# A change to a kernel

A Trainium2 kernel in Tile. Each change is traced through the code before it is run; then its result is given, and at the end why.

## The inputs

From the reference program:

~~~python
D_MODEL = 1024
BATCH = 1
SEQ = 256
DEPTH = 2
GRID_W = 64
MEM_LEN = 256
HEAD_DIM = 64
Q_BLOCK = 128
ROPE_THETA = 10000.0
LN_EPS = 1e-5
RMS_EPS = 1e-6
NA_HEADS = 4
NA_ROWS = 8
NA_COLS = 16
GQA_HEADS = 8
GQA_KV_HEADS = 2
GQA_GROUP = GQA_HEADS // GQA_KV_HEADS
MLA_HEADS = 4
MLA_Q_RANK = 256
MLA_KV_RANK = 128
MLA_NOPE = 64
MLA_ROPE = 32
MLA_V = 64
N_BRANCH = 3
A_WIDTH = NA_HEADS * HEAD_DIM
B_WIDTH = GQA_HEADS * HEAD_DIM
C_WIDTH = MLA_HEADS * MLA_V
IN_SPLITS = (A_WIDTH, A_WIDTH, A_WIDTH,
             B_WIDTH, GQA_KV_HEADS * HEAD_DIM, GQA_KV_HEADS * HEAD_DIM,
             MLA_Q_RANK, MLA_KV_RANK, MLA_ROPE,
             N_BRANCH * D_MODEL)
IN_COLS = sum(IN_SPLITS)
MEM_HEADS = 4
MEM_HEAD_DIM = D_MODEL // MEM_HEADS
D_FF = ((8 * D_MODEL // 3 + 127) // 128) * 128
N_EXPERTS = 8
TOP_K = 2
N_DENSE = (DEPTH + 1) // 2
N_MOE = DEPTH // 2
ALPHA = (2 * DEPTH) ** 0.25
BETA = (8 * DEPTH) ** -0.25
ROT_DIM = HEAD_DIM // 4
ROPE_THETA_2 = 500000.0
def setup_inputs(seed=0):
    out = dict(first_inputs(seed))
    for name, value in second_inputs(seed + 1).items():
        if name != "x":
            out[name + "_2"] = value
    return out
def setup_inputs(seed=0):
    import zlib
    import numpy as np
    out = dict(_drawn_inputs(seed))
    spreads = {}
    factors = {'na_rpb': 2.678,
     'gqa_q_norm': 7.368,
     'gqa_k_norm': 7.962,
     'mla_q_norm': 4.23,
     'mla_kv_norm': 3.431,
     'qk_norm_g_2': 3.703,
     'diff_subln_g_2': 4.268}
    for name, (base, spread) in spreads.items():
        noise = np.random.default_rng([zlib.crc32(name.encode()), seed]).standard_normal(out[name].shape)
        drawn = base * np.exp(spread * noise) if base else spread * noise
        out[name] = jnp.asarray(drawn.astype(out[name].dtype))
    for name, factor in factors.items():
        out[name] = (out[name] * factor).astype(out[name].dtype)
    return out
~~~

## The kernel

This version passes the check below. Parts that the changes do not touch are left out, as marked.

~~~python
import math
from contextlib import ExitStack, nullcontext
import numpy as np
import concourse.bass as bass
import concourse.tile as tile
from concourse import mybir
from concourse.masks import make_identity
from concourse._compat import with_exitstack
F32 = mybir.dt.float32
F32R = mybir.dt.float32r
BF16 = mybir.dt.bfloat16
I32 = mybir.dt.int32
# ... lines 13 to 16 left out
P = 128
D = 1024
S = 256
KC = D // P
DEPTH = 2
DFF = 2816
FC = DFF // P
NEXP = 8
ALPHA = (2 * DEPTH) ** 0.25
LN_EPS = 1e-5
RMS_EPS = 1e-6
NEG = -1.0e30
GONE = -3.0e38
SLOTS = 128
RAW_BUFS = 7
SPLIT_BUFS = 8
TAIL = 8
AHEAD = 4
LEAD = 30
# ... lines 36 to 43 stand in the diff
    out = []
    rest = value
    for _ in range(parts):
        m, e = math.frexp(rest)
        part = math.ldexp(round(math.ldexp(m, bits)), e - bits)
        out.append(part)
        rest -= part
    return out
class _Net:
    def __init__(self, ctx, tc, d, out):
        self.tc, self.nc, self.d, self.out = tc, tc.nc, d, out
        pool = lambda n, b, **k: ctx.enter_context(tc.tile_pool(name=n, bufs=b, **k))
        self.wp = pool("wp", SPLIT_BUFS)
        self.tp = pool("tp", 2)
# ... lines 58 to 70 stand in the diff
        self.ident = c.tile([P, P], F32, name="ident")
        make_identity(nc, self.ident)
        self.identb = c.tile([P, P], BF16, name="identb")
        nc.vector.tensor_copy(self.identb, self.ident)
    def const(self, name, shape, src):
        t = self.cp.tile([P] + list(shape), F32, name=name)
        self.nc.sync.dma_start(t, src)
        return t
    def load_consts(self):
        d, c, nc = self.d, self.cp, self.nc
        self.rope_b = self.const("rope_b", [2, 128], d["c_rope_b"].rearrange("(t p) c -> p t c", p=P))
        self.rope_c = self.const("rope_c", [2, 64], d["c_rope_c"].rearrange("(t p) c -> p t c", p=P))
        self.namask = self.const("namask", [64], d["c_namask"])
        self.flipm = self.const("flipm", [P], d["c_flip"])
        self.causal = self.const("causal", [P], d["c_causal"])
        self.row = self.const("row", [264], d["c_row"][0].partition_broadcast(P))
# ... lines 87 to 90 left out
    def ptile(self):
        return self.pp.tile([P, 640], F32, tag="p", name="p")
    def qtile(self):
        return self.qp.tile([P, 512], F32, tag="q", name="q")
    def mm(self):
        return self.pmm.tile([P, 512], F32, tag="mm", name="mm")
    def ps_s(self):
        return self.psS.tile([P, 512], F32, tag="S", name="pS")
    def ps_t(self):
        return self.psT.tile([P, 512], F32, tag="T", name="pT")
    def new_x(self):
        return (self.tp.tile([P, KC, S], F32R, tag="Th", name="Th"),
                self.tp.tile([P, KC, S], F32R, tag="Tl", name="Tl"))
    def big(self, dt=F32):
        return (self.cp.tile([P, 6144], dt, tag="G", name="G"), self.cp.tile([P, 5952], dt, tag="Z", name="Z"))
    def copy(self, out, in_):
        self.flip ^= 1
        if self.flip:
            self.nc.scalar.copy(out, in_)
        else:
            self.nc.vector.tensor_copy(out, in_)
    def unit(self, *pieces):
        n = sum(p.shape[2] for p in pieces)
        cuts = [sum(q.shape[2] for q in pieces[:i]) for i in range(len(pieces))]
        return self.split_unit(pieces[0].shape[1], n,
                               [(slice(None), slice(o, o + p.shape[2]), p) for o, p in zip(cuts, pieces)])
    def unit_rows(self, pieces):
        a = sum(p.shape[1] for p in pieces)
        cuts = [sum(q.shape[1] for q in pieces[:i]) for i in range(len(pieces))]
# ... lines 120 to 131 stand in the diff
                nc.vector.tensor_sub(lo, raw, hi.bitcast(F32))
        return hi, lo
    def behind_chain(self):
        if not self.chain:
            return nullcontext()
        self.ahead += 1
        return self.tc.issue_after(self.chain[0 if self.ahead <= AHEAD else -1][1])
    def mm3(self, ps, a, b, first, last):
        mm = self.nc.tensor.matmul
        mm(ps, a[0], b[0], start=first, stop=False)
        mm(ps, a[0], b[1], start=False, stop=False)
        mm(ps, a[1], b[0], start=False, stop=last)
    def proj(self, X, W, pieces, evac, toks=2):
        n = sum(b - a for a, b in pieces)
        per = 2 if n > 256 else 4
        units = [self.unit(*[W[k * P:(k + per) * P, a:b].rearrange("(k p) n -> p k n", p=P) for a, b in pieces])
                 for k in range(0, KC, per)]
        for t in range(toks):
            ps = self.mm()[:, :n]
            for k in range(KC):
                u = units[k // per]
                self.mm3(ps, (X[0][:, k, t * P:(t + 1) * P], X[1][:, k, t * P:(t + 1) * P]),
                         (u[0][:, k % per], u[1][:, k % per]), k == 0, k == KC - 1)
            evac(t, ps)
    def proj_t(self, X, W, c0, evac):
        us = [self.unit(W[k * P:(k + 4) * P, c0:c0 + 256].rearrange("(k p) n -> p k n", p=P)) for k in (0, 4)]
        ps = self.mm().rearrange("p (j s) -> p j s", j=2)
        for j in range(2):
            for k in range(KC):
                u, kk = us[k // 4], k % 4
                self.mm3(ps[:, j], (u[0][:, kk, j * P:(j + 1) * P], u[1][:, kk, j * P:(j + 1) * P]),
                         (X[0][:, k], X[1][:, k]), k == 0, k == KC - 1)
        evac(ps)
    def proj_acc(self, lhs, W, kc, fin):
        tail = min(TAIL, kc)
        self.chain, self.ahead = [], 0
        acc = [[self.ps_s(), self.ps_s()], None]
        acc[1] = [self.mm(), self.mm()]
        def step(u, k, t):
            a = lhs(k, t)
            for half in range(2):
                cs = slice(half * 512, (half + 1) * 512)
                self.mm3(acc[t][half], a, (u[0][:, 0, cs], u[1][:, 0, cs]), k == 0, k == kc - 1)
        def get(k):
            return self.unit(W[k * P:(k + 1) * P].rearrange("(k p) n -> p k n", p=P))
# ... lines 177 to 185 left out
    def split_out(self, ps, hi, lo, scale=None):
        nc = self.nc
        if scale is None:
            a = nc.scalar.copy(hi, ps)
            b = nc.vector.tensor_sub(lo, ps, hi.bitcast(F32))
        else:
            a = nc.scalar.activation(hi, ps, AF.Copy, scale=scale)
            b = nc.vector.scalar_tensor_tensor(lo, ps, scale, hi.bitcast(F32), ALU.mult, ALU.subtract)
        return a.ins, b.ins
    def transpose_split(self, srcs, hi, lo, scale=None):
        ps = self.ps_t()
        n = len(srcs)
        for j, s in enumerate(srcs):
            self.nc.tensor.transpose(ps[:, j * P:(j + 1) * P], s, self.ident)
        return self.split_out(ps[:, :n * P].rearrange("p (n s) -> p n s", n=n), hi, lo, scale)
    def to_x(self, src, t, X, scale=None):
        for g in range(2):
            sl = (slice(None), slice(4 * g, 4 * g + 4), slice(t * P, (t + 1) * P))
            last = self.transpose_split([src[:, (4 * g + j) * P:(4 * g + j + 1) * P] for j in range(4)],
                                        X[0][sl], X[1][sl], scale)
        return last
    def rsqrt(self, v, n):
# ... lines 208 to 210 left out
        nc.vector.tensor_scalar(y.bitcast(I32), y.bitcast(I32), -1, 0x5F3759DF, ALU.mult, ALU.add)
        nc.vector.tensor_scalar(m, v, -0.5, None, ALU.mult)
        for _ in range(3):
            if n == 1:
                nc.vector.scalar_tensor_tensor(t, y, m, y, ALU.mult, ALU.mult)
# ... lines 216 to 218 left out
            nc.vector.scalar_tensor_tensor(y, t, 1.5, y, ALU.add, ALU.mult)
        return y
    def bcast_row(self, src):
        t = self.gp.tile([P, D], F32, tag="gb", name="gb")
        self.nc.sync.dma_start(t, src.partition_broadcast(P))
        return t
    def layer_norm(self, halves, dst, g, b, sums):
        nc = self.nc
        nmu, ss, v = self.small(1), self.small(2), self.small(1)
        nc.vector.tensor_scalar(nmu, sums[:, 0:1], sums[:, 1:2], -1.0 / D, ALU.add, ALU.mult)
        for i in range(2):
            nc.scalar.activation(self.ptile()[:, :512], halves[i], AF.Square, bias=nmu, accum_out=ss[:, i:i + 1])
        for i in range(2):
            s = slice(i * 512, (i + 1) * 512)
            nc.vector.scalar_tensor_tensor(dst[:, s], halves[i], nmu, g[:, s], ALU.add, ALU.mult)
        nc.vector.tensor_scalar(v, ss[:, 0:1], ss[:, 1:2], 1.0 / D, ALU.add, ALU.mult)
        nc.vector.tensor_scalar(v, v, LN_EPS, None, ALU.add)
        r = self.rsqrt(v, 1)
        for i in range(2):
            s = slice(i * 512, (i + 1) * 512)
            nc.vector.scalar_tensor_tensor(dst[:, s], dst[:, s], r, b[:, s], ALU.mult, ALU.add)
    def post_norm(self, g, b, X):
        nc = self.nc
        def fin(t, acc):
            x = self.h[:, t]
            parts, sums = [], self.small(2)
            for i in range(2):
                s = slice(i * 512, (i + 1) * 512)
                parts.append(self.ptile()[:, :512])
                nc.vector.scalar_tensor_tensor(parts[i], x[:, s], ALPHA, acc[i], ALU.mult, ALU.add,
                                               accum_out=sums[:, i:i + 1])
            self.layer_norm(parts, x, g, b, sums)
            self.chain.append(self.to_x(x, t, X))
        return fin
    def rms_to_x(self, t, g, X):
# ... lines 254 to 256 left out
        for i in range(2):
            nc.scalar.activation(self.ptile()[:, :512], x[:, i * 512:(i + 1) * 512], AF.Square,
                                 scale=1.0 / 32.0, accum_out=ss[:, i:i + 1])
        nc.vector.scalar_tensor_tensor(v, ss[:, 0:1], RMS_EPS, ss[:, 1:2], ALU.add, ALU.add)
        r = self.rsqrt(v, 1)
        for i in range(2):
            xn = self.ptile()[:, :512]
            s = slice(i * 512, (i + 1) * 512)
            nc.vector.scalar_tensor_tensor(xn, x[:, s], r, g[:, s], ALU.mult, ALU.mult)
            sl = (slice(None), slice(4 * i, 4 * i + 4), slice(t * P, (t + 1) * P))
            last = self.transpose_split([xn[:, j * P:(j + 1) * P] for j in range(4)], X[0][sl], X[1][sl])
# ... lines 268 to 297 left out
    def probs_t(self, prob, causal):
        nc = self.nc
        ps = self.ps_t()
        if causal:
            blocks = [(0, 0), (0, 1), (1, 1)]
            src = [0, P, 2 * P]
        else:
            blocks = [(0, 0), (0, 1), (1, 0), (1, 1)]
            src = [0, 2 * P, P, 3 * P]
# ... lines 307 to 312 left out
    def pv(self, yps, pt, v, causal):
        mm = self.nc.tensor.matmul
# ... lines 315 to 319 left out
    def interleave(self, starts, fillers, first=0):
        fillers = list(fillers)
        for f in fillers[:first]:
            f()
        fillers = fillers[first:]
        done, finish = 0, None
        for i, s in enumerate(starts):
            nxt = s()
            upto = (i + 1) * len(fillers) // len(starts)
            for f in fillers[done:upto]:
                f()
            done = upto
            if finish:
                finish()
            finish = nxt
        finish()
    def attend_pair(self, heads, Y, chunk, causal, bias=None, add=None):
# ... lines 337 to 339 left out
        for j, (q, k, v) in enumerate(heads):
# ... lines 341 to 354 left out
            src = sc[:, :n]
            if add is not None:
                nc.vector.tensor_add(prob, src, add)
                src = prob
# ... lines 359 to 361 left out
        def finish():
            pts = [self.probs_t(prob, causal) for prob in probs]
            yps = self.ps_t()[:, :S]
# ... lines 365 to 368 left out
    def mixer1(self, l, X):
        nc, d = self.nc, self.d
        W = d["w_in"][l]
        G, Z = self.big()
# ... lines 373 to 377 left out
        qC = self.gp.tile([P, 4, S], F32, tag="gb", name="qC")
        kC = self.gp.tile([P, 4, S], F32, tag="gb", name="kC")
        gates = G.rearrange("p (c s) -> p c s", s=S)
        Y = self.new_x()
        gain = self.bp.tile([P, 640], F32, tag="gain", name="gain", bufs=1)
        tab = self.bp.tile([P, 2, 2, 128], F32, tag="tab", name="tab", bufs=1)
# ... lines 384 to 404 left out
        for t in range(2):
# ... lines 406 to 417 left out
            sl = (slice(None), slice(5, 8), slice(t * P, (t + 1) * P))
            self.transpose_split([stg[:, j * P:(j + 1) * P] for j in range(3)], Y[0][sl], Y[1][sl])
        zchunk(512, 1024)
        for i in range(2):
            self.proj_t(X, W, 256 * i,
                        lambda ps, i=i: nc.scalar.activation(qkA[:, 2 * i:2 * i + 2], ps, AF.Copy,
                                                             scale=1.0 if i else 0.125))
# ... lines 425 to 450 left out
        for t in range(2):
# ... lines 452 to 461 left out
            for i, (h0, nh) in enumerate(((0, 8), (8, 2))):
                hs = slice(h0, h0 + nh)
# ... lines 464 to 467 left out
            for kv in range(2):
                hs = slice(4 * kv, 4 * kv + 4)
# ... lines 470 to 498 left out
        def gate(j):
            self.proj_t(X, W, 1952 + 256 * j,
                        lambda ps: nc.scalar.activation(gates[:, 2 * j:2 * j + 2], ps, AF.Tanh, scale=0.5))
        order = [(pair_a, 0), (pair_a, 1), (pair_c, 0), (pair_c, 1)] + [(pair_b, c) for c in range(4)]
        self.interleave([lambda f=f, c=c: f(c) for f, c in order], [lambda j=j: gate(j) for j in range(12)], FIRST_1)
# ... lines 504 to 518 left out
        ps = self.ps_t()
# ... lines 520 to 526 left out
    def na_bias(self, l, h, t):
# ... lines 528 to 530 left out
        base = (l * 4 + h) * 15 * 127
        for r2 in range(2):
            r = 2 * t + r2
            src = bass.AP(rp.tensor, base + (7 - r) * 127, [[1, 64], [127, 4], [1, 64]])
# ... lines 535 to 537 left out
    def merge(self, Y, branches, gates):
# ... lines 539 to 541 left out
        for c in range(4):
            cs = slice(256 * c, 256 * c + 256)
# ... lines 544 to 565 left out
    def out_proj(self, X, W, fin):
        self.proj_acc(self.lhs_of(X), W, KC, fin)
    def mem_prep(self):
        G = self.cp.tile([P, 6144], F32R, tag="G", name="G")
        M = tuple(G[:, o:o + 2048].rearrange("p (k s) -> p k s", k=KC) for o in (0, 2048))
        for t in range(2):
            for g in range(2):
                raw = self.ptile()[:, :512]
                self.nc.sync.dma_start(raw, self.d["mem"][0, t * P:(t + 1) * P, g * 512:(g + 1) * 512])
                sl = (slice(None), slice(4 * g, 4 * g + 4), slice(t * P, (t + 1) * P))
                self.transpose_split([raw[:, j * P:(j + 1) * P] for j in range(4)], M[0][sl], M[1][sl])
        return M
    def mem_kv(self, l, M):
        d = self.d
        Z = self.cp.tile([P, 5952], F32, tag="Z", name="Z")
        self.kM = Z[:, 0:2048].rearrange("p (k s) -> p k s", k=KC)
        self.vM = Z[:, 2048:4096].rearrange("p (t c) -> p t c", t=2)
        W = d["mem_wkv"][l]
        for u in range(4):
            self.proj_t(M, W, 256 * u, lambda ps, u=u: self.copy(self.kM[:, 2 * u:2 * u + 2], ps))
        for u in range(2):
            self.proj(M, W, [(1024 + 512 * u, 1536 + 512 * u)],
                      lambda t, ps, u=u: self.copy(self.vM[:, t, 512 * u:512 * u + 512], ps))
    def mem_attn(self, l, X):
        nc, d = self.nc, self.d
        Y = self.new_x()
        off = [0, S, 2 * S]
        qs = [self.gp.tile([P, 4, S], F32, tag="gb", name="qM") for _ in range(2)]
        for h in range(4):
            dst = qs[h // 2][:, 2 * (h % 2):2 * (h % 2) + 2]
            self.proj_t(X, d["mem_wq"][l], 256 * h,
                        lambda ps, dst=dst: nc.scalar.activation(dst, ps, AF.Copy, scale=1.0 / 16.0))
        for h in range(4):
            qM = qs[h // 2][:, 2 * (h % 2):2 * (h % 2) + 2]
            sc = self.ps_s()
            for t in range(2):
                for c in range(2):
                    nc.tensor.matmul(sc[:, t * S:(t + 1) * S], qM[:, c, t * P:(t + 1) * P],
                                     self.kM[:, 2 * h + c], start=c == 0, stop=c == 1)
            prob = self.ptile()[:, :512]
# ... lines 606 to 608 left out
            yps = self.ps_t().rearrange("p (c s) -> p c s", c=2)
            for c in range(2):
                co = h * 256 + c * P
                self.pv(yps[:, c], pt, lambda kc, co=co: self.vM[:, kc, co:co + P], False)
            self.split_out(yps, Y[0][:, 2 * h:2 * h + 2], Y[1][:, 2 * h:2 * h + 2])
        return Y
    def swiglu_act(self, pa, pg, th, s):
        nc = self.nc
        nc.vector.scalar_tensor_tensor(th, th, 1.0, pa, ALU.add, ALU.mult)
        nc.vector.scalar_tensor_tensor(s, th, 0.5, pg, ALU.mult, ALU.mult)
    def ffn(self, X, wa, wg, wd, fin):
        nc = self.nc
        hi, lo = (a[:, :FC * S].rearrange("p (k s) -> p k s", k=FC) for a in self.big(F32R))
        keep = {}
        def on_a(t, ps):
            th = self.ptile()[:, :512]
            nc.scalar.activation(th, ps.rearrange("p j s -> p (j s)") if t is None else ps, AF.Tanh, scale=0.5)
            keep[t] = (ps, th)
        for c0 in range(0, T_FROM, 512):
            def on_g(t, ps, c0=c0):
                pa, th = keep[t]
                s = self.ptile()[:, :512]
                self.swiglu_act(pa, ps, th, s)
                sl = (slice(None), slice(c0 // P, c0 // P + 4), slice(t * P, (t + 1) * P))
                self.transpose_split([s[:, j * P:(j + 1) * P] for j in range(4)], hi[sl], lo[sl])
            self.proj(X, wa, [(c0, c0 + 512)], on_a)
            self.proj(X, wg, [(c0, c0 + 512)], on_g)
        for c0 in range(T_FROM, DFF, 256):
            def on_g_t(ps, ks=slice(c0 // P, c0 // P + 2)):
                pa, th = keep[None]
                s = self.ptile()[:, :512].rearrange("p (j s) -> p j s", j=2)
                self.swiglu_act(pa, ps, th.rearrange("p (j s) -> p j s", j=2), s)
                self.split_out(s, hi[:, ks], lo[:, ks])
            self.proj_t(X, wa, c0, lambda ps: on_a(None, ps))
            self.proj_t(X, wg, c0, on_g_t)
        self.proj_acc(self.lhs_of((hi, lo)), wd, FC, fin)
    def route(self, X):
        nc, d = self.nc, self.d
        area = self.bp.tile([P, 512], F32, tag="tab", name="routing", bufs=1)
        sel, gate, pos = (area[:, o:o + 16].rearrange("p (t e) -> p t e", t=2) for o in (0, 16, 32))
        rt = area[:, 64:128].rearrange("p (k e) -> p k e", k=KC)
# ... lines 650 to 654 left out
        selb = self.sp.tile([P, 2, NEXP], BF16, tag="rp", name="selb", bufs=4)
        rw = self.sp.tile([P, 2, KC, NEXP], F32R, tag="rp", name="rw", bufs=4)
        nc.scalar.copy(rw[:, 0], rt)
        nc.vector.tensor_sub(rw[:, 1], rt, rw[:, 0].bitcast(F32))
        for t in range(2):
            tok = slice(t * P, (t + 1) * P)
            ps = self.mm()
            for k in range(KC):
                self.mm3(ps[:NEXP, :P], (rw[:, 0, k], rw[:, 1, k]), (X[0][:, k, tok], X[1][:, k, tok]),
                         k == 0, k == KC - 1)
            lt = area[:NEXP, 256 + P * t:256 + P * t + P]
            nc.vector.tensor_copy(lt, ps[:NEXP, :P])
            pt = self.ps_t()
            nc.tensor.transpose(pt[:, :NEXP], lt, self.ident[:NEXP, :NEXP])
            lg, m8, two, work, nm, ex, sm, rc = (self.small(8) for _ in range(8))
            nc.vector.memset(two, -3.2e38)
            nc.vector.tensor_copy(lg, pt[:, :NEXP])
# ... lines 672 to 675 left out
            nc.vector.tensor_scalar(sel[:, t], work, -2.0e38, None, ALU.is_lt)
            nc.vector.tensor_scalar(nm[:, 0:1], m8[:, 0:1], -1.0, None, ALU.mult)
            nc.scalar.activation(ex, lg, AF.Exp, bias=nm[:, 0:1])
            nc.vector.scalar_tensor_tensor(ex, ex, 1.0, sel[:, t], ALU.mult, ALU.mult, accum_out=sm[:, 0:1])
            nc.vector.reciprocal(rc[:, 0:1], sm[:, 0:1])
            nc.vector.tensor_scalar(gate[:, t], ex, rc[:, 0:1], None, ALU.mult)
        ps = self.mm()
        mm = nc.tensor.matmul
        mm(ps[:, 0:8], trib[:, 0], selb[:, 0], start=True, stop=True)
        mm(ps[:, 8:16], trib[:, 0], selb[:, 1], start=True, stop=False)
        mm(ps[:, 8:16], trib[:, 1], selb[:, 0], start=False, stop=True)
        mm(ps[:, 16:24], trib[:, 1], selb[:, 0], start=True, stop=False)
        mm(ps[:, 16:24], trib[:, 1], selb[:, 1], start=False, stop=True)
        nc.vector.tensor_copy(pos, ps[:, 0:16].rearrange("p (t e) -> p t e", t=2))
        most = self.small(1)
        mosti = self.sp.tile([P, 1], I32, tag="mosti", name="mosti", bufs=1)
        nc.vector.tensor_reduce(most, ps[:, 16:24], AX.X, ALU.max)
        nc.vector.tensor_copy(mosti, most)
        return sel, gate, pos, mosti
    def moe(self, X):
        nc = self.nc
        route = self.route(X)
        hs = [a.rearrange("p k s -> p (k s)").rearrange("p (t c) -> p t c", t=2) for a in self.new_x()]
        for t in range(2):
            nc.scalar.copy(hs[0][:, t], self.h[:, t])
# ... lines 701 to 725 stand in the diff
            for j in range(2):
                k = 2 * g + j
                for t in range(2):
                    for part in range(2):
                        mm(ps[:, j], hs[part][:, t, k * P:(k + 1) * P], place[:, t].rearrange("p e s -> p (e s)"),
                           start=t == 0 and part == 0, stop=t == 1 and part == 1)
            self.split_out(ps, xg[0][:, 2 * g:2 * g + 2], xg[1][:, 2 * g:2 * g + 2])
        back = self.qp.tile([P, 2, 2, P], F32R, tag="q", name="back")
        ps = self.ps_t().rearrange("p (e t s) -> p e t s", e=2, t=2)
        for t in range(2):
# ... lines 736 to 744 stand in the diff
        hi, lo = (a[:, o:o + FC * P].rearrange("p (k s) -> p k s", k=FC) for a in mids)
        wgu = d["moe_w_gu"][0, e]
        wd = d["moe_w_down"][0, e]
        for c0, c1 in FF_CHUNKS:
            n = c1 - c0
            keep = []
            def on_a(t, ps):
                th = self.ptile()[:, :n]
                nc.scalar.activation(th, ps, AF.Tanh, scale=0.5)
                keep.append((ps, th))
            def on_g(t, ps):
                pa, th = keep[0]
                s = self.ptile()[:, :n]
                self.swiglu_act(pa, ps, th, s)
                self.transpose_split([s[:, j * P:(j + 1) * P] for j in range(n // P)],
                                     hi[:, c0 // P:c1 // P], lo[:, c0 // P:c1 // P])
            self.proj(X, wgu, [(c0, c1)], on_a, toks=1)
            self.proj(X, wgu, [(DFF + c0, DFF + c1)], on_g, toks=1)
        yps = [self.ps_s(), self.ps_s()]
        for k in range(FC):
            u = self.unit(wd[k * P:(k + 1) * P].rearrange("(k p) n -> p k n", p=P))
# ... lines 766 to 771 stand in the diff
            self.split_out(yps[hf], yh[:, cs], yl[:, cs])
        for t in range(2):
            for hf in range(2):
                cs = slice(hf * 512, (hf + 1) * 512)
                ps = self.ps_t()
                nc.tensor.matmul(ps, back[:, t], yh[:, cs], start=True, stop=False)
# ... lines 778 to 783 stand in the diff
        posf = self.bp.tile([P, 2, 1], F32, tag="posf", name="posf", bufs=1)
        nc.sync.dma_start(posi, d["positions_2"][0].rearrange("(t p) -> p t", p=P))
        nc.vector.tensor_copy(posf.rearrange("p t o -> p (t o)"), posi)
        self.cs2 = self.cp.tile([P, 2, 2, 8], F32, name="cs2")
        r = self.small(16).rearrange("p (t c) -> p t c", t=2)
        k = self.small(16).rearrange("p (t c) -> p t c", t=2)
        nc.vector.tensor_mul(r, posf.to_broadcast([P, 2, 8]), self.row[:, None, 0:8].to_broadcast([P, 2, 8]))
        two_pi = 2.0 * math.pi
        magic = 1.5 * 2.0 ** 23
        for period in (two_pi * 512.0, two_pi):
            nc.vector.tensor_scalar(k, r, 1.0 / period, None, ALU.mult)
            nc.vector.tensor_scalar(k, k, magic, None, ALU.add)
            nc.vector.tensor_scalar(k, k, magic, None, ALU.subtract)
            for part in _split_const(period, TWO_PI_PARTS_BITS, 4):
                nc.vector.scalar_tensor_tensor(r, k, -part, r, ALU.mult, ALU.add)
# ... lines 799 to 801 left out
        nc.vector.scalar_tensor_tensor(k, r, -1.0, r, ALU.mult, ALU.max)
        nc.vector.tensor_scalar(k, k, -1.0, math.pi / 2.0, ALU.mult, ALU.add)
        nc.scalar.activation(self.cs2[:, :, 0], k, AF.Sin)
    def rms_heads(self, x, nh, gains):
        nc = self.nc
        n = nh * 64
        sq = self.ptile()[:, :n]
# ... lines 809 to 811 left out
        nc.vector.tensor_scalar(v, ss, 1.0 / 64.0, RMS_EPS, ALU.mult, ALU.add)
# ... lines 813 to 829 left out
    def heads_t(self, stg, dst, nq):
        nc = self.nc
        ps = self.ps_t()
        for j in range(4):
            nc.tensor.transpose(ps[:, j * P:(j + 1) * P], stg[:, j * P:(j + 1) * P], self.ident)
        v = ps.rearrange("p (j s) -> p j s", j=4)
        if nq:
            nc.scalar.activation(dst[:, :nq], v[:, :nq], AF.Copy, scale=0.125)
        if nq < 4:
            self.copy(dst[:, nq:], v[:, nq:])
    def mixer2(self, l, X):
        nc, d = self.nc, self.d
        W = d["w_in_2"][l]
        G, Z = self.big()
        gates = G.rearrange("p (c s) -> p c s", s=S)
# ... lines 845 to 852 left out
        qC = self.gp.tile([P, 4, S], F32, tag="gb", name="qC")
        kC = self.gp.tile([P, 4, S], F32, tag="gb", name="kC")
        Y = self.new_x()
        lam_init = 0.8 - 0.6 * math.exp(-0.3 * l)
        gain = self.bp.tile([P, 640], F32, tag="gain", name="gain", bufs=1)
# ... lines 858 to 861 left out
        nc.vector.tensor_scalar(sub, sub, 1.0 - lam_init, None, ALU.mult)
        lp = self.bp.tile([P, 256], F32, tag="tab", name="lp", bufs=1)
# ... lines 864 to 871 left out
        wis = [self.sp.tile([P, 8], F32, tag="wi", name="wi", bufs=2) for _ in range(2)]
        def on_a(t, ps):
            stg = self.ptile()
            sv = stg[:, :512].rearrange("p (h c) -> p h c", h=8)
            nc.scalar.copy(stg[:, :320], ps[:, :320])
            nc.scalar.copy(stg[:, 320:384], ps[:, 384:448])
            nc.scalar.copy(vA[:, t], ps[:, 320:384])
            nc.scalar.activation(wis[t], ps[:, 448:456], AF.Copy, scale=512.0 ** -0.5)
# ... lines 880 to 884 left out
        def on_qi(t, ps):
            stg = self.ptile()[:, :512]
            nc.scalar.copy(stg, ps)
            self.rope2(stg.rearrange("p (h c) -> p h c", h=8), 8, t)
            self.heads_t(stg, qI[:, :, t * P:(t + 1) * P], 0)
        def on_qkb(t, ps):
            stg = self.ptile()[:, :512]
            sv = stg.rearrange("p (h c) -> p h c", h=8)
            nc.scalar.copy(stg, ps)
            self.rms_heads(sv, 8, [(0, 4, gq[2]), (4, 4, gq[3])])
            self.rope2(sv, 8, t)
            self.heads_t(stg, qkB[:, :, t * P:(t + 1) * P], 2)
        def on_c(dst, g, nq):
            def f(t, ps):
                stg = self.ptile()[:, :512]
                sv = stg.rearrange("p (h c) -> p h c", h=8)
                nc.scalar.copy(stg, ps)
                self.rms_heads(sv, 8, [(0, 8, g)])
# ... lines 903 to 912 stand in the diff
            acc = isc[:, off[t]:off[t + 1]]
            for h in range(8):
                b = 64 * (h % 2)
                ki = qkA[b:b + 64, 3 - h % 2, :nk]
                sc = self.ps_s()[:, :nk]
                nc.tensor.matmul(sc, qI[b:b + 64, h // 2, t * P:(t + 1) * P], ki, start=True, stop=True)
                rl = self.ptile()[:, :nk]
                nc.scalar.activation(rl, sc, AF.Relu)
                if h == 0:
                    nc.vector.tensor_scalar(acc, rl, wis[t][:, 0:1], None, ALU.mult)
                else:
                    nc.vector.scalar_tensor_tensor(acc, rl, wis[t][:, h:h + 1], acc, ALU.mult, ALU.add)
            dg = isc[:, off[t + 1] - P:off[t + 1]]
            nc.vector.tensor_add(dg, dg, self.causal)
            wk = work[:, off[t]:off[t + 1]]
            for i in range(8):
                m8 = self.small(8)
                src = acc if i == 0 else wk
                nc.vector.max(m8, src)
                nc.vector.match_replace(wk, m8, src, GONE)
# ... lines 933 to 940 stand in the diff
        def pair_b(c):
            heads = []
            for j in range(2):
                b = slice(64 * j, 64 * j + 64)
                vo = 64 * (2 * c + j)
                heads.append((toks(qkB[b, c]), qkB[b, 2 + c], lambda kc, vo=vo: vB[:, kc, vo:vo + 64]))
            return self.attend_pair(heads, Y, 2 + c, True)
        def pair_a(c):
            heads = []
            for j in range(2):
# ... lines 951 to 965 stand in the diff
                              (2, [((w1,), 1, i, 4 + i) for i in range(4)]),
                              (0, [((w0,), 0, i, i) for i in range(2)])], gates)
    def diff_head(self, h, qC, kC, vC, nlam, outs):
        nc = self.nc
        mm = nc.tensor.matmul
        off = [0, P, P + S]
        probs, rcs = [], []
        for c in range(2):
            b = slice(64 * c, 64 * c + 64)
            sc = self.ps_s()
            for t in range(2):
                nk = P * (t + 1)
                mm(sc[:, off[t]:off[t + 1]], qC[b, h, t * P:(t + 1) * P], kC[b, h, :nk], start=True, stop=False)
                mm(sc[:, off[t + 1] - P:off[t + 1]], self.identb, self.causb, start=False, stop=True)
            pr = self.ptile()[:, :384]
            rcs.append(self.softmax_head(sc[:, :384], pr, off, True))
            probs.append(pr)
        nr = self.small(2)
        nc.vector.tensor_scalar(nr, rcs[1], nlam, None, ALU.mult)
        self.divide(probs[0], rcs[0], off)
        for t in range(2):
            s = slice(off[t], off[t + 1])
            nc.vector.scalar_tensor_tensor(probs[0][:, s], probs[1][:, s], nr[:, t:t + 1], probs[0][:, s],
                                           ALU.mult, ALU.add)
        def finish():
            pt = self.probs_t(probs[0], True)
            hs = slice(h * P, (h + 1) * P)
            ps = self.ps_t()
            mm(ps[:, 0:P], pt[:, 0:P], vC[:, 0, hs], start=True, stop=True)
            mm(ps[:, P:2 * P], pt[:, P:2 * P], vC[:, 0, hs], start=True, stop=False)
            mm(ps[:, P:2 * P], pt[:, 2 * P:3 * P], vC[:, 1, hs], start=False, stop=True)
            for t in range(2):
                nc.scalar.copy(outs[t][:, hs], ps[:, t * P:(t + 1) * P])
        return finish
    def diff_out(self, t, outs, sub, Y):
        nc = self.nc
        x = outs[t]
        sq = self.ptile()[:, :512]
# ... lines 1004 to 1006 left out
        nc.vector.tensor_scalar(v, ss, 1.0 / 128.0, RMS_EPS, ALU.mult, ALU.add)
# ... lines 1008 to 1011 left out
        sl = (slice(None), slice(4, 8), slice(t * P, (t + 1) * P))
        self.transpose_split([x[:, j * P:(j + 1) * P] for j in range(4)], Y[0][sl], Y[1][sl])
    def embed(self):
        nc, d = self.nc, self.d
        parts = [[self.ptile()[:, :512] for _ in range(2)] for _ in range(2)]
        g = b = None
        for t in range(2):
            for i in range(2):
                nc.sync.dma_start(parts[t][i], d["x"][0, t * P:(t + 1) * P, i * 512:(i + 1) * 512])
            if t == 0:
                g, b = self.bcast_row(d["emb_ln_g"]), self.bcast_row(d["emb_ln_b"])
        X = self.new_x()
        for t in range(2):
            sums = self.small(2)
            for i in range(2):
                if t == 0:
                    nc.vector.tensor_reduce(sums[:, i:i + 1], parts[t][i], AX.X, ALU.add)
                else:
                    nc.scalar.activation(self.ptile()[:, :512], parts[t][i], AF.Copy, accum_out=sums[:, i:i + 1])
            with self.tc.issue_after(self.chain[0][1]) if t else nullcontext():
                self.layer_norm(parts[t], self.h[:, t], g, b, sums)
                self.chain.append(self.to_x(self.h[:, t], t, X))
# ... lines 1034 to 1036 left out
    def block1_layer(self, l, X):
# ... lines 1038 to 1040 left out
        X = self.new_x()
# ... lines 1042 to 1044 left out
        X = self.new_x()
        self.out_proj(Y, d["mem_wo"][l], self.post_norm(*self.ln_rows(l, 1), X))
        if l == 0:
            Xn = self.new_x()
            self.ffn(X, d["ffn_w_gu"][0][:, :DFF], d["ffn_w_gu"][0][:, DFF:], d["ffn_w_down"][0],
# ... lines 1050 to 1053 left out
        for t in range(2):
            parts, sums = [], self.small(2)
            for i in range(2):
                parts.append(self.ptile()[:, :512])
                nc.vector.tensor_scalar(parts[i], self.h[:, t, i * 512:(i + 1) * 512], 1.0, 0.0, ALU.mult, ALU.add,
                                        accum_out=sums[:, i:i + 1])
            self.layer_norm(parts, self.h[:, t], g, b, sums)
# ... lines 1061 to 1068 left out
        X = self.new_x()
# ... lines 1070 to 1077 left out
        X = self.embed()
        for l in range(DEPTH):
            X = self.block1_layer(l, X)
        X = self.new_x()
# ... lines 1082 to 1089 left out
_INS = ["x", "mem", "emb_ln_g", "emb_ln_b", "w_in", "na_rpb", "gqa_q_norm", "gqa_k_norm", "mla_q_norm",
        "mla_kv_norm", "mla_w_uq", "mla_w_ukv", "w_proj_a", "w_proj_b", "w_proj_c", "w_out", "mem_wq", "mem_wkv",
        "mem_wo", "ln_g", "ln_b", "ffn_w_gu", "ffn_w_down", "moe_router", "moe_w_gu", "moe_w_down", "positions_2",
# ... lines 1093 to 1095 left out
def constants():
    f = np.float32
    t = np.arange(S)
    row, col = (t // 64).astype(f), (t % 64).astype(f)
# ... lines 1100 to 1140 left out
~~~

## The check

Each version is built for the chip and then run in the instruction-level simulator with its race detector on. The run must end, and the outputs must be finite and agree with the reference within bounds. A version can fail by a data race, a semaphore race, a deadlock, NaN or inf, wrong values, a read of memory that it has not written, or a refusal by the build. The simulator fills memory that was never written with NaN and refuses most reads of bytes that still belong to an earlier tile. Tile gives a tile its slot at its first write; tiles of one tag take their slots in the order in which the code first writes them, while other ready work may be reordered; a deadlock over slots is found when the kernel is built.

## Change 1, to the kernel above

~~~diff
--- before.py
+++ after.py
@@ -36,8 +36,17 @@
 LEAD_1 = 30
 LEAD_2 = 30
 T_FROM = 512
+NEXT_SPLIT = 8
+NEXT_RAW = 7
+QB = 3
 FIRST_1 = 0
 FIRST_2 = 0
+F1 = 0
+F2 = 0
+F3 = 0
+F4 = 0
+F5 = 0
+F6 = 0
 FF_CHUNKS = [(i, min(i + 512, DFF)) for i in range(0, DFF, 512)]
 TWO_PI_PARTS_BITS = 12
 def _split_const(value, bits, parts):
@@ -58,13 +67,14 @@
         self.cp = pool("cp", 1)
         self.gp = pool("gp", 2)
         self.pp = pool("pp", 5)
-        self.qp = pool("qp", 3)
+        self.qp = pool("qp", QB)
         self.sp = pool("sp", 32)
         self.bp = pool("bp", 2)
         self.pmm = pool("pmm", 4, space=PSUM)
         self.psS = pool("psS", 2, space=PSUM)
         self.psT = pool("psT", 2, space=PSUM)
         self.flip = 0
+        self.early = []
         self.chain, self.ahead, self.lead = [], 0, LEAD
         c, nc = self.cp, self.nc
         self.h = c.tile([P, 2, D], F32, name="h")
@@ -120,12 +130,20 @@
         return self.split_unit(a, pieces[0].shape[2],
                                [(slice(o, o + p.shape[1]), slice(None), p) for o, p in zip(cuts, pieces)])
     def split_unit(self, a, n, pieces):
-        nc = self.nc
+        if self.early:
+            shape, raw, parts = self.early.pop(0)
+            assert shape == (a, n)
+            return parts or self.split_raw(a, n, raw)
+        return self.split_raw(a, n, self.load_raw(a, n, pieces))
+    def load_raw(self, a, n, pieces):
         raw = self.wp.tile([P, a, n], F32, tag="raw", name="raw", bufs=RAW_BUFS)
+        for rows, cols, src in pieces:
+            self.nc.sync.dma_start(raw[:, rows, cols], src)
+        return raw
+    def split_raw(self, a, n, raw):
+        nc = self.nc
         hi = self.wp.tile([P, a, n], F32R, tag="hi", name="hi")
         lo = self.wp.tile([P, a, n], F32R, tag="lo", name="lo")
-        for rows, cols, src in pieces:
-            nc.sync.dma_start(raw[:, rows, cols], src)
         with self.tc.high_priority(offset=self.lead) if self.lead else nullcontext():
             nc.scalar.copy(hi, raw)
             with self.behind_chain():
@@ -701,25 +719,37 @@
             nc.vector.tensor_sub(hs[1][:, t], self.h[:, t], hs[0][:, t].bitcast(F32))
             nc.scalar.activation(self.h[:, t], self.h[:, t], AF.Copy, scale=ALPHA)
         state = route[:3] + (hs, self.big(F32R))
+        early = []
+        for i in range(min(NEXT_RAW + NEXT_SPLIT, 16)):
+            c, k = divmod(i, 4)
+            c0 = (c % 2) * DFF + 512 * (c // 2)
+            src = self.d["moe_w_gu"][0, 0][2 * k * P:2 * (k + 1) * P, c0:c0 + 512].rearrange("(k p) n -> p k n", p=P)
+            raw = self.load_raw(2, 512, [(slice(None), slice(None), src)])
+            early.append(((2, 512), raw, self.split_raw(2, 512, raw) if i < NEXT_SPLIT else None))
+        first = self.gather(0, state)
         over = nc.values_load(route[3][0:1, 0:1], min_val=0, max_val=S)
         with self.tc.If(over > SLOTS):
-            self.experts(SLOTS, state)
-        self.experts(0, state)
-    def experts(self, base, state):
+            for e in range(NEXP):
+                self.overflow(e, state)
+        self.early = early
+        self.chain = []
         for e in range(0, NEXP, 2):
-            self.expert_pair(e, base, state)
-    def expert_pair(self, e0, base, state):
-        nc = self.nc
-        self.chain = []
-        sel, gate, pos, hs, mids = state
+            xg, back = self.gather(e, state) if e else first
+            for j in range(2):
+                sl = slice(j * P, (j + 1) * P)
+                self.expert(e + j, j, (xg[0][:, :, sl], xg[1][:, :, sl]), back[:, j], state[1], state[4])
+    def mark(self, dst, t, e, base, state):
+        sel, _, pos = state[:3]
+        self.nc.vector.tensor_scalar(dst, self.row[:, 8 + base:8 + base + P], pos[:, t, e:e + 1], sel[:, t, e:e + 1],
+                                     ALU.is_equal, ALU.mult)
+    def gather(self, e0, state):
+        nc = self.nc
+        hs = state[3]
         mm = nc.tensor.matmul
-        slots = self.row[:, 8 + base:8 + base + P]
         place = self.qp.tile([P, 2, 2, P], F32R, tag="q", name="place")
         for t in range(2):
             for j in range(2):
-                e = e0 + j
-                nc.vector.tensor_scalar(place[:, t, j], slots, pos[:, t, e:e + 1], sel[:, t, e:e + 1],
-                                        ALU.is_equal, ALU.mult)
+                self.mark(place[:, t, j], t, e0 + j, 0, state)
         xg = self.new_x()
         for g in range(4):
             ps = self.ps_t().rearrange("p (k s) -> p k s", k=2)
@@ -736,9 +766,7 @@
             for j in range(2):
                 nc.tensor.transpose(ps[:, j, t], place[:, t, j].bitcast(F32), self.ident)
         nc.scalar.copy(back, ps)
-        for j in range(2):
-            sl = slice(j * P, (j + 1) * P)
-            self.expert(e0 + j, j, (xg[0][:, :, sl], xg[1][:, :, sl]), back[:, j], gate, mids)
+        return xg, back
     def expert(self, e, j, X, back, gate, mids):
         nc, d = self.nc, self.d
         o = j * FC * P
@@ -766,6 +794,9 @@
             for hf in range(2):
                 cs = slice(hf * 512, (hf + 1) * 512)
                 self.mm3(yps[hf], (hi[:, k], lo[:, k]), (u[0][:, 0, cs], u[1][:, 0, cs]), k == 0, k == FC - 1)
+        self.scatter(e, yps, back, gate)
+    def scatter(self, e, yps, back, gate):
+        nc = self.nc
         yh, yl = (self.gp.tile([P, D], F32R, tag="gb", name="y") for _ in range(2))
         for hf in range(2):
             cs = slice(hf * 512, (hf + 1) * 512)
@@ -778,6 +809,56 @@
                 nc.tensor.matmul(ps, back[:, t], yl[:, cs], start=False, stop=True)
                 x = self.h[:, t, cs]
                 nc.vector.scalar_tensor_tensor(x, ps, gate[:, t, e:e + 1], x, ALU.mult, ALU.add)
+    def overflow(self, e, state):
+        nc, d = self.nc, self.d
+        hs, mids = state[3], state[4]
+        mm = nc.tensor.matmul
+        both = self.qp.tile([P, 2, 2, P], F32R, tag="q", name="both")
+        place, back = both[:, 0], both[:, 1]
+        for t in range(2):
+            self.mark(place[:, t], t, e, SLOTS, state)
+        hi, lo = (a[:, :FC * P].rearrange("p (k s) -> p k s", k=FC) for a in mids)
+        xh, xl = (a[:, FC * P:FC * P + D].rearrange("p (k s) -> p k s", k=KC) for a in mids)
+        for g in range(2):
+            ps = self.ps_t().rearrange("p (k s) -> p k s", k=4)
+            for j in range(4):
+                k = 4 * g + j
+                for t in range(2):
+                    for part in range(2):
+                        mm(ps[:, j], hs[part][:, t, k * P:(k + 1) * P], place[:, t],
+                           start=t == 0 and part == 0, stop=t == 1 and part == 1)
+            self.split_out(ps, xh[:, 4 * g:4 * g + 4], xl[:, 4 * g:4 * g + 4])
+        ps = self.ps_t()
+        for t in range(2):
+            nc.tensor.transpose(ps[:, t * P:(t + 1) * P], place[:, t].bitcast(F32), self.ident)
+        nc.scalar.copy(back, ps[:, :S].rearrange("p (t s) -> p t s", t=2))
+        def weights(src):
+            n = src.shape[1]
+            raw = self.ptile()[:, :n]
+            wh, wl = (self.pp.tile([P, 640], F32R, tag="p", name="w")[:, :n] for _ in range(2))
+            nc.sync.dma_start(raw, src)
+            nc.scalar.copy(wh, raw)
+            nc.vector.tensor_sub(wl, raw, wh.bitcast(F32))
+            return wh, wl
+        wgu, wd = d["moe_w_gu"][0, e], d["moe_w_down"][0, e]
+        for c0, c1 in FF_CHUNKS:
+            n = c1 - c0
+            pa, pg = self.mm()[:, :n], self.mm()[:, :n]
+            for ps, o in ((pa, 0), (pg, DFF)):
+                for k in range(KC):
+                    self.mm3(ps, (xh[:, k], xl[:, k]), weights(wgu[k * P:(k + 1) * P, o + c0:o + c1]),
+                             k == 0, k == KC - 1)
+            th, s = (self.gp.tile([P, D], F32, tag="gb", name="act")[:, :n] for _ in range(2))
+            nc.scalar.activation(th, pa, AF.Tanh, scale=0.5)
+            self.swiglu_act(pa, pg, th, s)
+            self.transpose_split([s[:, j * P:(j + 1) * P] for j in range(n // P)],
+                                 hi[:, c0 // P:c1 // P], lo[:, c0 // P:c1 // P])
+        yps = [self.ps_s(), self.ps_s()]
+        for k in range(FC):
+            for hf in range(2):
+                cs = slice(hf * 512, (hf + 1) * 512)
+                self.mm3(yps[hf], (hi[:, k], lo[:, k]), weights(wd[k * P:(k + 1) * P, cs]), k == 0, k == FC - 1)
+        self.scatter(e, yps, back, state[1])
     def rope_tables2(self):
         nc, d = self.nc, self.d
         posi = self.bp.tile([P, 2], I32, tag="posi", name="posi", bufs=1)
@@ -903,10 +984,20 @@
                 self.rope2(sv, 8, t)
                 self.heads_t(stg, dst[:, :, t * P:(t + 1) * P], nq)
             return f
+        def gate(j):
+            self.proj_t(X, W, 3272 + 256 * j,
+                        lambda ps: nc.scalar.activation(gates[:, 2 * j:2 * j + 2], ps, AF.Tanh, scale=0.5))
+        fill = [lambda j=j: gate(j) for j in range(12)]
+        def some(n):
+            for _ in range(n):
+                fill.pop(0)()
         self.lead = LEAD_2
         self.proj(X, W, [(0, 384), (896, 968)], on_a)
+        some(F1)
         self.proj(X, W, [(384, 896)], on_qi)
+        some(F2)
         self.proj(X, W, [(968, 1480)], on_qkb)
+        some(F3)
         off = [0, P, P + S]
         for t in range(2):
             nk = P * (t + 1)
@@ -933,8 +1024,11 @@
             nc.vector.tensor_scalar(acc, wk, -2.0e38, NEG, ALU.is_gt, ALU.mult)
             nc.vector.tensor_add(dg, dg, self.causal)
         self.proj(X, W, [(1480, 1736)], lambda t, ps: self.copy(vB[:, t], ps))
+        some(F4)
         self.proj(X, W, [(1736, 2248)], on_c(qC, gq[4], 4))
+        some(F5)
         self.proj(X, W, [(2248, 2760)], on_c(kC, gq[5], 0))
+        some(F6)
         self.proj(X, W, [(2760, 3272)], lambda t, ps: self.copy(vC[:, t], ps))
         def toks(ap):
             return lambda t: ap[:, t * P:(t + 1) * P]
@@ -951,15 +1045,12 @@
                 b = slice(64 * j, 64 * j + 64)
                 heads.append((toks(qkA[b, c]), qkA[b, 2 + j], lambda kc: vA[:, kc]))
             return self.attend_pair(heads, Y, c, True, add=isc)
-        def gate(j):
-            self.proj_t(X, W, 3272 + 256 * j,
-                        lambda ps: nc.scalar.activation(gates[:, 2 * j:2 * j + 2], ps, AF.Tanh, scale=0.5))
         outs = [Z[:, 1024 + 512 * t:1536 + 512 * t] for t in range(2)]
         order = [(pair_b, 0), (pair_b, 1)]
         order += [(lambda h: self.diff_head(h, qC, kC, vC, nlam, outs), h) for h in range(4)]
         order += [(lambda t: lambda: self.diff_out(t, outs, sub, Y), 0), (lambda t: lambda: self.diff_out(t, outs, sub, Y), 1)]
         order += [(pair_a, 0), (pair_a, 1)]
-        self.interleave([lambda f=f, c=c: f(c) for f, c in order], [lambda j=j: gate(j) for j in range(12)], FIRST_2)
+        self.interleave([lambda f=f, c=c: f(c) for f, c in order], fill, FIRST_2)
         wb = d["w_branch_2"][l]
         w0, w1 = wb[0:512], wb[512:1024]
         return self.merge(Y, [(1, [((w0,), 0, 2 + i, 2 + i) for i in range(2)]),
~~~

### Trace

1. Hunks in order.
   - Constants: `NEXT_SPLIT = 8`, `NEXT_RAW = 7`, `QB = 3`, and F1 to F6 all 0.
   - `__init__`: pool qp takes `QB`; `self.early = []`.
   - `split_unit` is divided into `load_raw` (tag raw, 7 slots) and `split_raw` (tags hi and lo, 8 slots), with a list popped first.
   - `moe`: 15 early loads, 8 early splits, `first = self.gather(0, state)` before the If, `overflow` inside it, then the expert loop.
   - `mark`, `gather` and `scatter` are factored out.
   - `overflow` is new, with tags q, p, gb, T, mm, S and the mids G and Z.
   - `mixer2`: `gate` moves up, and `fill` is popped by `some(n)`.

2. Constants and pools. `QB` is 3 and qp had 3, so there is no change. No new tag appears. "both" is [P,2,2,P], 2048 bytes, the size of the q tiles. "w" is [P,640], the size of p. "act" is [P,D], 4096 bytes, the size of gb. Space does not grow.

3. Does the early list match what expert 0 asks for? `c, k = divmod(i, 4)` and `c0 = (c % 2) * DFF + 512 * (c // 2)`.
   - i=0: c=0, k=0, columns 0:512, rows 0:256.
   - i=4: columns 2816:3328, rows 0:256.
   - i=8: columns 512:1024. i=14: c=3, k=2, columns 3328:3840, rows 512:768.
   - Expert 0 calls `self.proj(X, wgu, [(c0, c1)], ...)` and then `[(DFF + c0, DFF + c1)]`. With n=512, `per` is 2 and the starts are k=0,2,4,6, giving four units of shape (2, 512).
   - The order a0, g0, a1, g1 is the list's order, and `assert shape == (a, n)` holds 15 times. The sixteenth unit (rows 768:1024 of g1) finds the list empty and loads itself. The expert is 0 in both places.

4. Can another caller take an early unit? `early` is local until `self.early = early`, which comes after the If. `gather` and `overflow` never call `unit`. The next caller is expert 0. `return parts or ...` sees a tuple, which is true, or None.

5. Slots of wp: is there a cycle?
   - Raws 0 to 6 take seven slots as the older units leave. Raw 7 needs raw 0, whose split is already in the code before it. Raw 14 needs raw 7, which is split at i=7.
   - Eight hi and eight lo tiles are then held, with raws 8 to 14 in all seven raw slots, across the If.
   - Inside the If no wp tile is made: `weights` uses `self.ptile()` and `self.pp.tile`.
   - After it, a0 and g0 use the eight pairs. Popping i=8 splits into hi number 9, which waits for a0's matmuls, earlier in the code and needing only hi 0 to 3. Raw number 16 waits for raw 8, split in chunk a1. No wait points forward.

6. `behind_chain` in the early splits: before, `self.chain = []` preceded the expert units. Now chain may still hold entries from the mem_wo `post_norm`. `issue_after(...[1])` adds edges to the vector instruction of `to_x`, which stands earlier in the code, and only orders instructions of that engine. The edge points backward and cannot close a cycle. `self.chain = []` after the If restores the former state.

7. Tp slots (2 per tag). X is read last by `route`. hs takes the other slot, and `first`'s xg takes X's. Both stay through the If, so would a new_x inside block? `overflow` puts xh and xl in `a[:, FC * P:FC * P + D]` of mids: 2816 to 3840, within 5952. None is asked for. In the loop, gather(2) waits for xg of pair 0, whose readers, experts 0 and 1, come earlier.

8. q slots (3). place and back of `first`, then `both`: three at most even if place is not yet free. Each further `both` can take the slot of the one before. back lives until expert 1, and gather(2) needs place and back, which two free slots serve.

9. `overflow` data.
   - `mark` with base 128 reads row[136:264], exactly the row's width. `both[:, 0]` is written for t=0 and 1 before the matmuls read it, and `both[:, 1]` by `nc.scalar.copy(back, ...)` before `scatter` reads it.
   - PSUM for xh: four groups of 128 columns in one bank, each with four matmuls, start on the first only. Group j ends before j+1 starts. The Trainium skill's PSUM page says the start clears bits and not data, so finished columns stay.
   - g=0 writes k 0 to 3 and g=1 writes k 4 to 7, so xh and xl are complete.
   - Chunks run 0:512 to 2560:2816 (n=256, two transposes). All 22 blocks of hi and lo are written before the down loop.
   - pa and pg are two of four mm banks. Each gets 24 matmuls, start at k=0 and stop at k=7.

10. p slots (5) in `weights`: raw, wh, wl, then raw, wh. The second wl needs the first raw, which its own subtraction frees. Later ones need earlier matmuls. gb: th and s fill two slots, then the next chunk waits for their readers; y and y follow. These orders all go backward.

11. Operand legality. Place, w, xh, xl and back are F32R tiles written by vector or scalar instructions. Transposes read `bitcast(F32)` with the F32 identity. `swiglu_act` takes one PSUM input per vector instruction: pa, then pg. No GpSimd or DMA operand is in PSUM.

12. Reads after the If. If the branch is skipped, does anything read bytes that only it wrote? Expert 0 writes hi and lo in mids from its own transposes before reading. h was scaled by ALPHA beforehand. `state[1]` is gate and `state[4]` is mids. back of `first` is written outside. If it runs, its adds into h precede the others, and the sum is the same up to rounding.

13. Over more than 128 tokens: slots 0 to 127 are handled outside and 128 to 255 inside, by the same comparison of pos with row. Padding slots give a zero column, so zero activations and nothing scattered.

14. `mixer2`: `some(0)` pops nothing. `fill` has twelve entries, which `interleave` copies. `gates` is defined above the new place of `gate`. Columns 3272 + 256j are unchanged.

15. Weighing. No cycle, stale read or illegal operand was found. The riskiest access is the set of wp and Th tiles written before the If and read after it. It is closed by `weights` allocating only from pp and by xh and xl living in mids. What remains is the builder's treatment of slots over the If and the omitted lines of `route`. The forecast is a pass.

Verdict before the run: it passes the check (chance of passing: 84 in 100).

### Result

The version deadlocked.

~~~text
DeadlockException: Deadlock detected!
Tile gain_36176 (needed by I-36177, InstDMACopy from kernel.py::939) is waiting for a slot of tag 'gain' (without tag= or offset=, a tile's tag is its name) of pool 'bp' (bufs=1); all of that tag's slots are held by gain_29799.
Tile lp_29803 (needed by I-29804, InstDMACopy from kernel.py::945) is waiting for a slot of tag 'tab' of pool 'bp' (bufs=1); all of that tag's slots are held by routing_8794.
Tile hi_20406 (needed by I-20408, InstTensorCopy from kernel.py::148) is waiting for a slot of tag 'hi' (without tag= or offset=, a tile's tag is its name) of pool 'wp' (bufs=8); all of that tag's slots are held by hi_8923, hi_8929, hi_8935, hi_8941, hi_8947, hi_8953, hi_8959, hi_8965.
Tile raw_20461 (needed by I-20462, InstDMACopy from kernel.py::141) is waiting for a slot of tag 'raw' (without tag= or offset=, a tile's tag is its name) of pool 'wp' (bufs=7); all of that tag's slots are held by raw_8969, raw_8971, raw_8973, raw_8975, raw_8977, raw_8979, raw_8981.
Tile both_9056 (needed by I-9055, BassTileConditionalBlock from kernel.py::731) is waiting for a slot of tag 'q' of pool 'qp' (bufs=3); only 1 of that tag's slots is held (by back_9034), but this control-flow block can't start until as many are free as its body uses.
If the tiles on a line above must be live at the same time, raise bufs= for their tag or give some of them another tag.
  line 1228, in kernel: with tile.TileContext(nc) as tc:
~~~

## Trying a fix

The last line of the message names the root: the conditional block needs `both_9056` of tag q and cannot start until as many of the 3 slots are free as its body uses. `overflow` makes a `both` on each of eight calls, so the body likely claims all 3. `self.gather(0, state)` now runs before the If, and `back_9034`, read by experts 0 and 1 after it, holds one: 3 wanted, 2 free. Step 8 let `both` reuse slots but missed this entry condition. The gain, tab, hi and raw lines are later work stuck behind the block. The body must ask for at most two q slots. One `both` for all eight experts does so without moving the early gather; raising `QB` could raise the claim with it. No printed tile of p, gb, T, mm or S crosses the If.

~~~diff
--- before.py
+++ after.py
@@ -730,6 +730,7 @@
         over = nc.values_load(route[3][0:1, 0:1], min_val=0, max_val=S)
         with self.tc.If(over > SLOTS):
+            both = self.qp.tile([P, 2, 2, P], F32R, tag="q", name="both")
             for e in range(NEXP):
-                self.overflow(e, state)
+                self.overflow(e, state, both)
         self.early = early
         self.chain = []
@@ -810,9 +811,8 @@
                 x = self.h[:, t, cs]
                 nc.vector.scalar_tensor_tensor(x, ps, gate[:, t, e:e + 1], x, ALU.mult, ALU.add)
-    def overflow(self, e, state):
+    def overflow(self, e, state, both):
         nc, d = self.nc, self.d
         hs, mids = state[3], state[4]
         mm = nc.tensor.matmul
-        both = self.qp.tile([P, 2, 2, P], F32R, tag="q", name="both")
         place, back = both[:, 0], both[:, 1]
         for t in range(2):
~~~

The body then uses one q slot while `back` of the first gather holds another, so the block can start. Rewriting `both` for the next expert must wait for the previous transposes and scatter matmuls; Tile tracks those accesses, and every wait points backward. No space is added. The remaining risk is a second entry condition, on gb or p, or a fault in the overflow branch that the deadlock hid; the former body also used those tags, so a pass is likelier. Chance of passing: 82 in 100.

The patched version passed the check.

The run confirms that the block can start once its body makes a single `both`, though the patched version was not run on a chip and nothing printed shows whether the inputs take the overflow branch. The line about `both_9056` is the last of the five waits, not the last line of the message. The patch cures the fault and keeps the early gather. It gives up the overlap that separate tiles could allow between overflow experts: each `mark` waits for the previous expert's reads of the same half. Making `first` after the `If` should also serve by the same rule, at the cost of that early gather; no run shows it.

## Why change 1 failed

The deciding rule is printed in the message: a control-flow block can't start until as many slots of a tag are free as its body uses, so here `back_9034`, which only later code releases, counts against it. Before the change each pair made `place` and `back` within the block or within the loop after it, so no printed `q` tile crossed the `If`. `hs` did cross it while the body made tiles of the same tags, and that block could start. The body itself read `hs`, while the new body does not read the early `back`; that this difference decides is inferred.

On a chip. The build stops while the instructions are being ordered, so no program exists and nothing reaches a chip.

The trace in hindsight. Step 8 went wrong: "Each further `both` can take the slot of the one before." It counted slots as if the body were straight code, where one free slot is enough to begin. The block is one discrete unit with an entry condition. Step 8 itself noted that "back lives until expert 1", which lies behind the block.

Step 7 asked the right question, what stays held through the `If` while the block asks for more of the tag, but only for the tp slots. Step 5 closed with "No wait points forward" for the wp slots alone. Step 15 then ranked the wp and `Th` tiles as riskiest; those tags cross the `If`, but the new body makes no tile of them, while it does of `q`. Step 15 named the treatment of slots over the `If` as open, yet did not test it. The patched version leaves the tiles of step 10 as they were and passes.

To carry over. When a change keeps a tile live across a Tile control-flow block such as an `If`, check each tag that is both held across it and allocated in its body. Before the block starts, as many slots as its body uses must be free, apart from those already held by tiles that the body itself uses, and a held tile that the body does not use and that only later code releases is not among them. Reuse between iterations inside the body should not be assumed to lower that count.
